# A change to a kernel

A Trainium2 kernel in Tile. Each change is traced through the code before it is run; then its result is given, and at the end why.

## The inputs

From the reference program:

~~~python
D_MODEL = 2048
BATCH = 1
SEQ = 256
DEPTH = 1
D_MIX = D_MODEL
A_HEADS = 4
A_HEAD_DIM = 128
A_VDIM = 2 * A_HEAD_DIM
A_WIDTH = A_HEADS * A_VDIM
Q_BLOCK = 128
M_HEADS = 4
M_QK_DIM = 128
M_VDIM = 256
M_WIDTH = M_HEADS * M_VDIM
M_CHUNK = 128
CONV_K = 4
GATE_CAP = 15.0
D_FF = 256 * ((8 * D_MODEL // 3 + 255) // 256)
EPS = 1e-6
SPLIT_SIZES = [
    A_HEADS * 2 * A_HEAD_DIM,
    A_HEADS * 2 * A_HEAD_DIM,
    A_WIDTH,
    M_HEADS * M_QK_DIM,
    M_HEADS * M_QK_DIM,
    M_WIDTH,
    M_WIDTH,
    M_HEADS,
    M_HEADS,
]
N_IN = sum(SPLIT_SIZES)
kernel_name = 'hymba_style_diffattn_mlstm_macaron'
_drawn_inputs = setup_inputs
def setup_inputs(seed: int = 0) -> dict:
    key = jax.random.key(seed)
    ks = jax.random.split(key, 24)
    f32 = jnp.float32
    def nrm(k, shape, scale):
        return jax.random.normal(k, shape, f32) * scale
    def gain(k, shape):
        return 1.0 + 0.02 * jax.random.normal(k, shape, f32)
    f_bias = jnp.linspace(3.0, 6.0, M_HEADS, dtype=f32)[None, :] + nrm(ks[13], (DEPTH, M_HEADS), 0.1)
    return {
        'x': nrm(ks[0], (BATCH, SEQ, D_MODEL), 1.0),
        'ffn1_norm': gain(ks[1], (DEPTH, D_MODEL)),
        'ffn1_w_gate': nrm(ks[2], (DEPTH, D_MODEL, D_FF), D_MODEL ** -0.5),
        'ffn1_w_up': nrm(ks[3], (DEPTH, D_MODEL, D_FF), D_MODEL ** -0.5),
        'ffn1_w_down': nrm(ks[4], (DEPTH, D_FF, D_MODEL), D_FF ** -0.5),
        'mix_norm': gain(ks[5], (DEPTH, D_MODEL)),
        'w_in': nrm(ks[6], (DEPTH, D_MODEL, N_IN), D_MODEL ** -0.5),
        'lam_q1': nrm(ks[7], (DEPTH, A_HEAD_DIM), 0.1),
        'lam_k1': nrm(ks[8], (DEPTH, A_HEAD_DIM), 0.1),
        'lam_q2': nrm(ks[9], (DEPTH, A_HEAD_DIM), 0.1),
        'lam_k2': nrm(ks[10], (DEPTH, A_HEAD_DIM), 0.1),
        'attn_head_norm': gain(ks[11], (DEPTH, A_HEADS, A_VDIM)),
        'conv_w': nrm(ks[12], (DEPTH, CONV_K, 1, 2 * M_HEADS * M_QK_DIM), CONV_K ** -0.5),
        'conv_b': nrm(ks[14], (DEPTH, 2 * M_HEADS * M_QK_DIM), 0.01),
        'b_igate': nrm(ks[15], (DEPTH, M_HEADS), 0.1),
        'b_fgate': f_bias,
        'mlstm_head_norm': gain(ks[16], (DEPTH, M_HEADS, M_VDIM)),
        'w_out': nrm(ks[17], (DEPTH, D_MIX, D_MODEL), D_MIX ** -0.5),
        'ffn2_norm': gain(ks[18], (DEPTH, D_MODEL)),
        'ffn2_w_gate': nrm(ks[19], (DEPTH, D_MODEL, D_FF), D_MODEL ** -0.5),
        'ffn2_w_up': nrm(ks[20], (DEPTH, D_MODEL, D_FF), D_MODEL ** -0.5),
        'ffn2_w_down': nrm(ks[21], (DEPTH, D_FF, D_MODEL), D_FF ** -0.5),
        'final_norm': gain(ks[22], (D_MODEL,)),
    }
def setup_inputs(seed=0):
    import zlib
    import numpy as np
    out = dict(_drawn_inputs(seed))
    spreads = {}
    factors = {'ffn1_norm': 5.133,
     'mix_norm': 2.869,
     'lam_k1': 3.802,
     'lam_q2': 3.709,
     'attn_head_norm': 142.518,
     'conv_b': 64.0,
     'b_igate': 200.0,
     'mlstm_head_norm': 188.994,
     'ffn2_norm': 28.343,
     'final_norm': 22.564}
    for name, (base, spread) in spreads.items():
        noise = np.random.default_rng([zlib.crc32(name.encode()), seed]).standard_normal(out[name].shape)
        drawn = base * np.exp(spread * noise) if base else spread * noise
        out[name] = __import__('jax').numpy.asarray(drawn.astype(out[name].dtype))
    for name, factor in factors.items():
        out[name] = (out[name] * factor).astype(out[name].dtype)
    return out
~~~

## The kernel

This version passes the check below. Parts that the changes do not touch are left out, as marked.

~~~python
import functools
import math
from contextlib import ExitStack
import concourse.bass as bass
import concourse.tile as tile
from concourse import mybir
from concourse._compat import with_exitstack
F32 = mybir.dt.float32
F32R = mybir.dt.float32r
BF16 = mybir.dt.bfloat16
AF = mybir.ActivationFunctionType
ALU = mybir.AluOpType
AX = mybir.AxisListType
PSUM = bass.MemoryType.PSUM
P = 128
D = 2048
S = 256
NT = S // P
KD = D // P
F = 5632
KF = F // P
CW = 512
NH = 4
DK = 128
VD = 256
EPS = 1e-6
CAP = 15.0
LAM_INIT = 0.8 - 0.6 * math.exp(0.0)
NEG = -1.0e30
UK = 2
NP = 4
PARTS = (4, 4, 3)
LK = 4
AHEAD = 400
XLATE = 75
WARM = 10
FLUSH = 3
G_FFN1, G_MIX, G_FFN2, G_CW, G_CB, G_ATT, G_ML = 0, 16, 32, 48, 80, 88, 96
N_PAR = 104
@with_exitstack
def tile_trunk_layer(ctx: ExitStack, tc: tile.TileContext, x, xt, par, bias_if, lamv, fnorm,
                     wg1, wu1, wd1, wqk0, wqk1, wqk2, win, wout, wg2, wu2, wd2, out):
    nc = tc.nc
    const = ctx.enter_context(tc.tile_pool(name="const", bufs=1))
    big = ctx.enter_context(tc.tile_pool(name="big", bufs=1))
    slots = ctx.enter_context(tc.tile_pool(name="slots", bufs=22))
    work = ctx.enter_context(tc.tile_pool(name="work", bufs=8))
    wr = ctx.enter_context(tc.tile_pool(name="wr", bufs=4))
    wrp = ctx.enter_context(tc.tile_pool(name="wrp", bufs=3))
    wsp = ctx.enter_context(tc.tile_pool(name="wsp", bufs=4))
    small = ctx.enter_context(tc.tile_pool(name="small", bufs=2))
    ps_acc = ctx.enter_context(tc.tile_pool(name="ps_acc", bufs=6, space=PSUM))
    ps_tr = ctx.enter_context(tc.tile_pool(name="ps_tr", bufs=2, space=PSUM))
    wqk = [wqk0, wqk1, wqk2]
    uid = [0]
    def nm(s):
        uid[0] += 1
        return f"{s}_{uid[0]}"
    prm = const.tile([P, N_PAR], F32, name="prm")
    nc.scalar.dma_start(prm, par)
    zeros = work.tile([P, CW], BF16, tag="w", name="zeros")
    nc.vector.memset(zeros, 0.0)
    touch = const.tile([1, 2], F32, name="touch")
    nc.vector.memset(touch, 0.0)
    nc.scalar.copy(touch[:, 0:1], touch[:, 1:2])
    warm = ps_tr.tile([P, CW], F32, tag="tr", name="warm")
    for _ in range(WARM):
        nc.tensor.matmul(warm, zeros[:, 0:P], zeros, start=True, stop=True)
    ident = const.tile([P, P], F32, name="ident")
    nc.gpsimd.memset(ident, 0.0)
    nc.gpsimd.affine_select(out=ident, in_=ident, compare_op=ALU.not_equal, fill=1.0, base=0,
                            pattern=[[-1, P]], channel_multiplier=1)
    ones = const.tile([P, P], F32, name="ones")
    nc.gpsimd.memset(ones, 1.0)
    upper = const.tile([P, P], F32, name="upper")
    nc.gpsimd.affine_select(out=upper, in_=ones, compare_op=ALU.is_ge, fill=0.0, base=0,
                            pattern=[[1, P]], channel_multiplier=-1)
    mhalf = const.tile([P, 8], F32, name="mhalf")
    nc.gpsimd.memset(mhalf, -0.5)
    ident_b = const.tile([P, P], BF16, name="ident_b")
    nc.vector.tensor_copy(ident_b, ident)
    mask_qk = const.tile([P, P], BF16, name="mask_qk")
# ... lines 83 to 85 left out
    mask_kq = const.tile([P, P], BF16, name="mask_kq")
# ... lines 87 to 89 left out
    nsel = const.tile([NH, NH, P], F32, name="nsel")
    nc.vector.tensor_scalar(nsel, ident[0:NH, 0:NH].unsqueeze(2).to_broadcast([NH, NH, P]),
                            -1.0, None, op0=ALU.mult)
    xres = big.tile([P, NT, D], F32, name="xres")
    def split_gain(src, gcol, hi, lo):
        nc.scalar.activation(hi, src, AF.Copy, scale=prm[:, gcol:gcol + 1])
        nc.vector.scalar_tensor_tensor(lo, src, prm[:, gcol:gcol + 1], hi.bitcast(F32),
                                       op0=ALU.mult, op1=ALU.subtract)
    def split(src, hi, lo):
        nc.scalar.copy(hi, src)
        nc.vector.tensor_tensor(out=lo, in0=src, in1=hi.bitcast(F32), op=ALU.subtract)
    def pair_tiles(pool, tag, shape):
        return (pool.tile(shape, F32R, tag=tag + "h", name=nm(tag + "h")),
                pool.tile(shape, F32R, tag=tag + "l", name=nm(tag + "l")))
    def load_w(src, pieces):
        raw = wr.tile([P, LK, src.shape[2]], F32, tag="raw", name=nm("raw"))
        with tc.high_priority(offset=AHEAD):
            o = 0
            for n in pieces:
                nc.sync.dma_start(raw[:, o:o + n, :], src[:, o:o + n, :])
                o += n
        return raw
    def split_w(raw, pieces):
        hi, lo = pair_tiles(wsp, "w", list(raw.shape))
        with tc.high_priority(offset=AHEAD):
            o = 0
            for n in pieces:
                split(raw[:, o:o + n, :], hi[:, o:o + n, :], lo[:, o:o + n, :])
                o += n
        return hi, lo
    def mm3(acc, lh, ll, rh, rl, first, last, on=False):
        nc.tensor.matmul(acc, lh, rh, start=first, stop=False, skip_group_check=on)
        nc.tensor.matmul(acc, lh, rl, start=False, stop=False, skip_group_check=on)
        nc.tensor.matmul(acc, ll, rh, start=False, stop=last, skip_group_check=on)
    def halves(xp, k, hb):
        if ("pair", k // 2) in xp:
            xh, xl = xp["pair", k // 2]
            i = 2 * (k % 2) + hb
            return xh[:, i, :], xl[:, i, :]
        xh, xl = xp[k // 4]
        sl = slice(hb * P, (hb + 1) * P)
        return xh[:, k % 4, sl], xl[:, k % 4, sl]
    pending = []
    def flush():
        for f in pending:
            f()
        pending.clear()
    def linear(xp, w, nk, last_units=1, ahead=None, in_pieces=False, w0=0):
        n = w.shape[3]
        accs = [ps_acc.tile([P, CW], F32, tag="acc", name=nm("acc"))[:, 0:n] for _ in range(NT)]
        def products(hb, u, rh, rl):
            for t in range(UK):
                k = u * UK + t
                mm3(accs[hb], *halves(xp, k, hb), rh[:, t, :], rl[:, t, :], k == 0, k == nk - 1)
        nu = nk // UK
        tail = []
        for u in range(nu):
            if u == FLUSH:
                flush()
            if ahead is not None and u % 2 == 0:
                ahead(u)
                ahead(u + 1)
            o = u * UK % LK
            if o == 0:
                raw = load_w(w[w0 + u * UK // LK],
                             (LK,) if not in_pieces else (UK, UK) if u else (1, 1, UK))
            rh, rl = split_w(raw[:, o:o + UK, :], (1, 1) if u == 0 and in_pieces else (UK,))
            products(0, u, rh, rl)
            if u < nu - last_units:
                products(1, u, rh, rl)
            else:
                tail.append((u, rh, rl))
        for t in tail:
            products(1, *t)
        return accs
    def rsq(ssum, n, div, name):
        v = small.tile([P, n], F32, tag="rsq_v", name=nm("rsqv"))
        nc.vector.tensor_scalar(v, ssum, 1.0 / div, EPS, op0=ALU.mult, op1=ALU.add)
        r = small.tile([P, n], F32, tag=name, name=nm(name))
        nc.gpsimd.tensor_tensor(out=r, in0=v, in1=mhalf[:, 0:n], op=ALU.pow)
        return r
    def square_sum(src, acc, scale=1.0):
        j = small.tile([P, CW], BF16, tag="junk", name=nm("junk"), bufs=1)
        nc.scalar.activation(j[:, 0:src.shape[-1]], src, AF.Square, scale=scale, accum_out=acc)
    def finish_norm(parts):
        tot = small.tile([P, NT], F32, tag="tot", name=nm("tot"))
        nc.vector.tensor_reduce(out=tot, in_=parts, axis=AX.X, op=ALU.add)
        return rsq(tot, NT, float(D), "rstd")
    def chunk_to_xt(c, gbase, xp, pairs=False):
        if not pairs:
            hi, lo = (slots.tile([P, 4, S], F32R, tag="s", name=nm("xt")) for _ in range(2))
            xp[c] = (hi, lo)
        for j in range(0, 4, 2):
            tr = ps_tr.tile([P, 2, S], F32, tag="tr", name=nm("tr"))
# ... lines 184 to 196 left out
    A1, B1, A2, B2, S1, S2, S3, S4 = range(8)
    def gained(src, gcol):
        g = slots.tile([P, 8, P], F32, tag="s", name=nm("xg"))
        for i in range(2):
            nc.scalar.activation(g[:, 2 * i:2 * i + 2, :].rearrange("p a b -> p (a b)"), src[:, i, :],
                                 AF.Copy, scale=prm[:, gcol + i:gcol + i + 1])
        return g
    def sum_tiles(xp, pair):
        xp["pair", pair] = tuple(slots.tile([P, 8, P], F32R, tag="s", name=nm("xs")) for _ in range(2))
        return xp["pair", pair]
    def sums(g):
        for o, a, b, op in ((S1, B1, B2, ALU.subtract), (S3, A1, B1, ALU.subtract),
                            (S2, S1, A1, ALU.subtract), (S4, A2, S2, ALU.add)):
            nc.vector.tensor_tensor(out=g[:, o, :], in0=g[:, a, :], in1=g[:, b, :], op=op)
    def residual(accs, c, scale, parts):
        for hb in range(NT):
            xs = xres[:, hb, c * CW:(c + 1) * CW]
            nc.vector.scalar_tensor_tensor(xs, accs[hb], scale, xs, op0=ALU.mult, op1=ALU.add)
            if parts is not None:
                square_sum(xs, parts[:, hb, c:c + 1])
    def hid_transposes(hs, hi, lo):
        for j in range(0, 4, 2):
            tr = ps_tr.tile([P, 2, S], F32, tag="tr", name=nm("tr"))
            for i in range(2):
                for hb in range(NT):
                    nc.tensor.transpose(tr[:, i, hb * P:(hb + 1) * P],
                                        hs[hb][:, (j + i) * P:(j + i + 1) * P], ident)
            split(tr, hi[:, j:j + 2, :], lo[:, j:j + 2, :])
    def wk(name):
        return work.tile([P, CW], F32, tag="w", name=nm(name))
    def gate(src, r):
        s = wk("sg")
        nc.scalar.activation(s, src, AF.Silu, scale=r)
        return s
    def gated(src, r, s):
        h = wk("hv")
        nc.vector.scalar_tensor_tensor(h, src, r, s, op0=ALU.mult, op1=ALU.mult)
        return h
    def soon(extra=40):
        return tc.high_priority(offset=AHEAD + extra)
    def paired(xp, wa, wb, nk, after_a):
        def bank():
            return ps_acc.tile([P, CW], F32, tag="acc", name=nm("acc"))
        def prod(acc, x, xi, w, wi, first, last, on=False):
            mm3(acc, x[0][:, xi, :], x[1][:, xi, :], w[0][:, wi, :], w[1][:, wi, :], first, last, on)
        def part(src, dst, i):
            split(src, dst[0][:, i, :], dst[1][:, i, :])
        def plain(w, k, accs, firsts, lasts, ons, hbs=(0, 1)):
            raw = wrp.tile([P, UK, CW], F32, tag="rawp", name=nm("rawp"))
            with tc.high_priority(offset=AHEAD):
                nc.sync.dma_start(raw, w[k // LK][:, k % LK:k % LK + UK, :])
            rh, rl = split_w(raw, (UK,))
            for hb in hbs:
                for t in range(UK):
                    mm3(accs[hb], *halves(xp, k + t, hb), rh[:, t, :], rl[:, t, :],
                        firsts[hb] and t == 0, lasts and t == UK - 1, ons[hb])
        raws = []
        n11, n21, p1, p7, p5, p6 = (bank() for _ in range(6))
        last = NP - 1
        late = None
        def late_p6(j, w, i):
            prod(p6, xp["pair", j], S2, w, i, j == 0, j == last)
        for j in range(NP):
            if j == 1:
                flush()
            x, k = xp["pair", j], 2 * j
            plain(wa, 2 * NP + k, (n11, n21), (j == 0,) * 2, False, (False,) * 2)
            raw = wr.tile([P, 4, CW], F32, tag="raw", name=nm("raw"))
            raws.append(raw)
            with tc.high_priority(offset=AHEAD):
                nc.sync.dma_start(raw[:, 0:2, :], wa[k // LK][:, k % LK:k % LK + 2, :])
                nc.sync.dma_start(raw[:, 2:4, :], wb[k // LK][:, k % LK:k % LK + 2, :])
                e = pair_tiles(wsp, "w", [P, 2, CW])
                part(raw[:, 0, :], e, 0)
                if late is not None:
                    part(late[:, 0, :], e, 1)
                    nc.gpsimd.dma_start(late[:, 0, :], late[:, 1, :], accum_op=ALU.add)
                nc.vector.tensor_tensor(out=raw[:, 0:4:2, :], in0=raw[:, 0:4:3, :],
                                        in1=raw[:, 2:3, :].to_broadcast([P, 2, CW]), op=ALU.add)
                f = pair_tiles(wsp, "w", [P, 2, CW])
                split(raw[:, 0:4:2, :], *f)
                nc.vector.tensor_tensor(out=raw[:, 0, :], in0=raw[:, 0, :], in1=raw[:, 3, :], op=ALU.add)
            prod(p1, x, A1, e, 0, j == 0, j == last)
            if late is not None:
                late_p6(j - 1, e, 1)
            prod(p7, x, S3, f, 1, j == 0, j == last)
            prod(p5, x, S1, f, 0, j == 0, j == last)
            late = raw
        with tc.high_priority(offset=AHEAD):
            e = pair_tiles(wsp, "w", [P, 2, CW])
            part(late[:, 0, :], e, 1)
            nc.gpsimd.dma_start(late[:, 0, :], late[:, 1, :], accum_op=ALU.add)
        late_p6(last, e, 1)
        u1, u2, u3, v = wk("u1"), wk("u2"), wk("u3"), wk("v")
        with soon():
            nc.scalar.copy(u1, p1)
            nc.vector.tensor_tensor(out=u2, in0=p6, in1=u1, op=ALU.add)
            nc.vector.tensor_tensor(out=u3, in0=p7, in1=u2, op=ALU.add)
            nc.vector.tensor_tensor(out=v, in0=p5, in1=u3, op=ALU.subtract)
        n12, n22 = p5, bank()
        def second(j):
            with tc.high_priority(offset=AHEAD):
                t = pair_tiles(wsp, "w", [P, 2, CW])
                split(raws[j][:, 0:2, :], *t)
            prod(n11, xp["pair", j], A2, t, 1, False, j == last)
            prod(n21, xp["pair", j], B2, t, 0, False, j == last)
        def third(j0):
            with tc.high_priority(offset=AHEAD):
                t = pair_tiles(wsp, "w", [P, 2, CW])
                for i in range(2):
                    part(raws[j0 + i][:, 3, :], t, i)
            for i in range(2):
                prod(n12, xp["pair", j0 + i], S4, t, i, False, False, True)
        def up(i, hbs=(0, 1)):
            plain(wb, 2 * NP + 2 * i, (n12, n22), (False, i == 0), i == NP - 1, (True, False), hbs)
        second(0)
        second(1)
        up(0)
        third(0)
        second(2)
        up(1)
        second(3)
        with soon():
            nc.vector.tensor_tensor(out=u1, in0=n11, in1=u1, op=ALU.add)
            nc.vector.tensor_tensor(out=u3, in0=n21, in1=u3, op=ALU.add)
            after_a([u1, u3])
        third(2)
        up(2)
        up(3)
        with soon():
            nc.vector.tensor_tensor(out=u2, in0=n12, in1=u2, op=ALU.subtract)
            nc.vector.tensor_tensor(out=v, in0=n22, in1=v, op=ALU.add)
        return [u2, v]
    def hidden(xp, rstd, wg, wu, chunks, first=None):
        hid = []
        for c in chunks:
            if c == 0 and first is not None:
                ag = linear(xp, wg[c], KD, ahead=first, in_pieces=True)
                r = rstd()
                sg = [gate(ag[hb], r[:, hb:hb + 1]) for hb in range(NT)]
                au = linear(xp, wu[c], KD)
            else:
                sg = []
                r = rstd()
                au = paired(xp, wg[c], wu[c], KD,
                            lambda ag: sg.extend(gate(ag[hb], r[:, hb:hb + 1]) for hb in range(NT)))
            with soon():
                hs = [gated(au[hb], r[:, hb:hb + 1], sg[hb]) for hb in range(NT)]
            hi = slots.tile([P, 4, S], F32R, tag="s", name=nm("hidh"))
            lo = slots.tile([P, 4, S], F32R, tag="s", name=nm("hidl"))
            pending.append(functools.partial(hid_transposes, hs, hi, lo))
            hid.append((hi, lo))
        return hid
    def ffn(xp, rstd, wg, wu, wd, finish, first=None):
        done = 0
        for part, n in enumerate(PARTS):
            hid = hidden(xp, rstd, wg, wu, range(done, done + n), first)
            for c in range(4):
                finish(c, functools.partial(linear, dict(enumerate(hid)), wd[c], n * 4, w0=done), part,
                       part == len(PARTS) - 1)
            done += n
    xp1 = {}
    gs = []
    def load_xt(u):
        k = u * UK
        c, o = k // 4, k % 4
        raw = slots.tile([P, UK, S], F32, tag="s", name=nm("xraw"))
        with tc.high_priority(offset=AHEAD):
            nc.sync.dma_start(raw, xt[:, k:k + UK, :])
            if u < NP:
                hi, lo = sum_tiles(xp1, u)
                for t in range(UK):
                    sl = slice(2 * t, 2 * t + 2)
                    split_gain(raw[:, t, :], G_FFN1 + k + t, hi[:, sl, :].rearrange("p a b -> p (a b)"),
                               lo[:, sl, :].rearrange("p a b -> p (a b)"))
                gs.append((raw, u, hi, lo))
            else:
                if o == 0:
                    xp1[c] = tuple(slots.tile([P, 4, S], F32R, tag="s", name=nm("xt")) for _ in range(2))
                hi, lo = xp1[c]
                for t in range(UK):
                    split_gain(raw[:, t, :], G_FFN1 + k + t, hi[:, o + t, :], lo[:, o + t, :])
        if u >= KD // UK - NP:
            raw, u0, hi, lo = gs.pop(0)
            g = gained(raw, G_FFN1 + u0 * UK)
            sums(g)
            split(g[:, 4:8, :], hi[:, 4:8, :], lo[:, 4:8, :])
        if u >= KD // UK - NT:
            hb = u - (KD // UK - NT)
            with tc.high_priority(offset=AHEAD - XLATE):
                nc.sync.dma_start(xres[:, hb, :], x[hb * P:(hb + 1) * P, :])
    parts1 = small.tile([P, NT, 4], F32, tag="parts", name="parts1")
    r1 = {}
    def rstd1():
        if not r1:
            for hb in range(NT):
                for c in range(4):
                    square_sum(xres[:, hb, c * CW:(c + 1) * CW], parts1[:, hb, c:c + 1])
            r1[0] = finish_norm(parts1)
        return r1[0]
    def mixt(shape, dt=F32, name="mx"):
        if math.prod(shape[1:]) <= 2 * (VD + 1):
            return work.tile(shape, dt, tag="w", name=nm(name))
        return slots.tile(shape, dt, tag="s", name=nm(name))
    parts2 = small.tile([P, NT, 4], F32, tag="parts", name="parts2")
    xp2 = {}
    def finish1(c, product, part, last):
        accs = product()
        residual(accs, c, 0.5, parts2 if last else None)
        if last:
            pending.append(functools.partial(chunk_to_xt, c, G_MIX, xp2))
    ffn(xp1, rstd1, wg1, wu1, wd1, finish1, first=load_xt)
    bif = const.tile([P, 8], F32, name="bif")
# ... lines 410 to 413 left out
    lsum = const.tile([P, 2], F32, name="lsum")
    nc.vector.tensor_reduce(out=lsum, in_=lv[:, 0:2, :], axis=AX.X, op=ALU.add)
    lexp = const.tile([P, 2], F32, name="lexp")
    nc.scalar.activation(lexp, lsum, AF.Exp)
    nlam = const.tile([P, 1], F32, name="nlam")
    nc.vector.tensor_tensor(out=nlam, in0=lexp[:, 1:2], in1=lexp[:, 0:1], op=ALU.subtract)
    nc.vector.tensor_scalar(nlam, nlam, -LAM_INIT, None, op0=ALU.add)
    gatt = const.tile([P, 8], F32, name="gatt")
    nc.vector.tensor_scalar(gatt, prm[:, G_ATT:G_ATT + 8], 1.0 - LAM_INIT, None, op0=ALU.mult)
    rm = {}
    def rstd2():
        if not rm:
            rm[0] = finish_norm(parts2)
        return rm[0]
    def evac(accs, dst):
        r = rstd2()
        for hb in range(NT):
            nc.scalar.activation(dst[hb], accs[hb], AF.Copy, scale=r[:, hb:hb + 1])
    def col_transposes(srcs, nct):
        t = mixt([P, nct, S], name="colT")
        def run():
            for j in range(0, nct, 2):
                tr = ps_tr.tile([P, 2, S], F32, tag="tr", name=nm("tr"))
                for i in range(2):
                    for hb in range(NT):
                        nc.tensor.transpose(tr[:, i, hb * P:(hb + 1) * P],
                                            srcs[hb][:, (j + i) * P:(j + i + 1) * P], ident)
                nc.scalar.copy(t[:, j:j + 2, :], tr)
        pending.append(run)
        return t
    def proj_T(c):
        accs = linear(xp2, win[c], KD)
        t = mixt([P, NT, CW], name="pj")
        evac(accs, [t[:, hb, :] for hb in range(NT)])
        return col_transposes([t[:, hb, :] for hb in range(NT)], 4)
    def conv_silu(src, i0):
        acc = mixt([P, NH, S], name="cv")
        for h in range(NH):
# ... lines 452 to 463 left out
    gp = const.tile([P, NT, 8], F32, name="gp")
    done = 0
    for c, w in enumerate(wqk):
        accs = linear(xp2, w, KD)
# ... lines 468 to 476 left out
        def run(t=t, nct=nct, done=done):
            for j in range(nct):
                i = done + j
                tr = ps_tr.tile([P, S], F32, tag="tr", name=nm("tr"))
                for hb in range(NT):
                    nc.tensor.transpose(tr[:, hb * P:(hb + 1) * P], t[:, hb, j * P:(j + 1) * P], ident)
                nc.scalar.copy(mT[i // NH][:, i % NH, :], tr)
# ... lines 484 to 488 left out
    def ct(shape, name):
        return const.tile(shape, F32, name=name)
# ... lines 491 to 515 left out
    mb = ps_acc.tile([P, CW], F32, tag="acc", name="mb")
# ... lines 517 to 529 left out
    mg = ps_acc.tile([P, CW], F32, tag="acc", name="mg")
    for hb in range(NT):
# ... lines 532 to 547 left out
    mm = ps_acc.tile([P, CW], F32, tag="acc", name="mmc")
    for hb in range(NT):
# ... lines 550 to 560 left out
        accs = linear(xp2, win[j], KD)
        for hb in range(NT):
# ... lines 563 to 568 left out
    for h in range(NH):
        rr = ps_acc.tile([P, CW], F32, tag="acc", name=nm("rr"))
# ... lines 571 to 578 left out
        st = ps_acc.tile([P, CW], F32, tag="acc", name=nm("st"))
# ... lines 580 to 583 left out
    def proj_tok(c0):
        ts = [mixt([P, 2, CW], name="pt") for _ in range(NT)]
        for j in range(2):
            accs = linear(xp2, win[c0 + j], KD)
            evac(accs, [ts[hb][:, j, :] for hb in range(NT)])
        return [t.rearrange("p a b -> p (a b)") for t in ts]
    den8 = ct([P, NT, NH], "den8")
    hms = [mixt([P, NH, VD], name="hm") for _ in range(NT)]
    for h in range(NH):
        for hb in range(NT):
            ps = ps_acc.tile([P, CW], F32, tag="acc", name=nm("num"))
# ... lines 595 to 609 left out
    for hb in range(NT):
# ... lines 611 to 623 left out
    for h in range(NH):
        q, k, o = qT[h // 2], kT[h // 2], 2 * (h % 2)
        mx = small.tile([P, 4], F32, tag="amx", name=nm("amx"))
        sm = small.tile([P, 4], F32, tag="asm", name=nm("asm"))
        e = mixt([P, 2, 3 * P], name="aexp")
        for hb in range(NT):
            n = (hb + 1) * P
            ps = ps_acc.tile([P, 2, S], F32, tag="acc", name=nm("sc"))
# ... lines 632 to 644 left out
        for hb in range(NT):
            n = (hb + 1) * P
            nl = small.tile([P, 1], F32, tag="nl", name=nm("nl"))
# ... lines 648 to 652 left out
        tr = ps_tr.tile([P, CW], F32, tag="tr", name=nm("tr"))
# ... lines 654 to 658 left out
    yT = []
    def y_tiles():
        yT.append((mixt([P, 4, S], F32R, "yh"), mixt([P, 4, S], F32R, "yl")))
        return yT[-1]
    def y_transposes(halves, kt, gain):
        hi, lo = yT[kt // 4]
        tr = ps_tr.tile([P, 2, S], F32, tag="tr", name=nm("tr"))
# ... lines 666 to 676 left out
    for h in range(NH):
        if h % 2 == 0:
            y_tiles()
        ps = ps_acc.tile([P, NT, VD], F32, tag="acc", name=nm("av"))
# ... lines 681 to 684 left out
        ss = small.tile([P, NT], F32, tag="ssa", name=nm("ssa"))
        for hb in range(NT):
# ... lines 687 to 689 left out
        for hb in range(NT):
            nc.vector.tensor_scalar(y[:, hb, :], ps[:, hb, :], ra[:, hb:hb + 1], None, op0=ALU.mult)
        pending.append(functools.partial(y_transposes, [y[:, hb, :] for hb in range(NT)], 2 * h, gatt))
    r = rstd2()
    for j in range(2):
        accs = linear(xp2, win[8 + j], KD)
        y_tiles()
        sg = mixt([P, NT, CW], name="og")
        for hb in range(NT):
            nc.scalar.activation(sg[:, hb, :], accs[hb], AF.Sigmoid, scale=r[:, hb:hb + 1])
        for i in range(2):
            h = 2 * j + i
            y = mixt([P, NT, VD], name="yb")
            for hb in range(NT):
                n = hb * NH + h
                nc.vector.scalar_tensor_tensor(y[:, hb, :], hms[hb][:, h, :], fm[:, n:n + 1],
                                               sg[:, hb, i * VD:(i + 1) * VD],
                                               op0=ALU.mult, op1=ALU.mult)
            pending.append(functools.partial(y_transposes, [y[:, hb, :] for hb in range(NT)], 8 + 2 * h,
                                             prm[:, G_ML:G_ML + 8]))
    parts3 = small.tile([P, NT, 4], F32, tag="parts", name="parts3")
    xp3 = {}
    for c in range(4):
        accs = linear(yT, wout[c], KD)
        residual(accs, c, 1.0, parts3)
        pending.append(functools.partial(chunk_to_xt, c, G_FFN2, xp3, c < NP // 2))
    r3 = {}
    def rstd3():
        if not r3:
            r3[0] = finish_norm(parts3)
        return r3[0]
    fn = []
    parts4 = [small.tile([P, 4], F32, tag=f"parts4{hb}", name=f"parts4{hb}") for hb in range(NT)]
    def store(hb):
        tot = small.tile([P, 1], F32, tag="tot4", name=nm("tot"))
        nc.vector.tensor_reduce(out=tot, in_=parts4[hb], axis=AX.X, op=ALU.add)
        r = rsq(tot, 1, float(D), "rstd4")
        for c in (1, 0, 3, 2):
            xs = xres[:, hb, c * CW:(c + 1) * CW]
            if c == 0 or c == 2:
                nc.scalar.activation(xs, xs, AF.Copy, scale=r)
            elif c == 1:
                nc.vector.tensor_scalar(xs, xs, r, None, op0=ALU.mult)
            else:
                nc.vector.scalar_tensor_tensor(xs, xs, r, fn[1][:, 1, :], op0=ALU.mult, op1=ALU.mult)
            (nc.sync if c % 2 else nc.scalar).dma_start(out[hb * P:(hb + 1) * P, c * CW:(c + 1) * CW], xs)
    def finish2(c, product, part, last):
        if not last:
            residual(product(), c, 0.5, None)
            return
        if not fn:
            fn.extend(slots.tile([P, 2, CW], F32, tag="s", name=nm("fn")) for _ in range(2))
            for i in range(2):
                nc.scalar.dma_start(fn[i], fnorm[i * 1024:(i + 1) * 1024].partition_broadcast(P))
        accs = product(last_units=3 if c == 3 else 1)
        for hb in range(NT):
            xs = xres[:, hb, c * CW:(c + 1) * CW]
            nc.vector.scalar_tensor_tensor(xs, accs[hb], 0.5, xs, op0=ALU.mult, op1=ALU.add)
            square_sum(xs, parts4[hb][:, c:c + 1])
            if c < 3:
                nc.vector.tensor_tensor(out=xs, in0=xs, in1=fn[c // 2][:, c % 2, :], op=ALU.mult)
            else:
                store(hb)
    ffn(xp3, rstd3, wg2, wu2, wd2, finish2)
def kernel(**inputs):
    import numpy as np
    import concourse.bacc as bacc
    from concourse.bass_utils import run_bass_kernel_spmd
    a = {k: np.asarray(v) for k, v in inputs.items()}
    def chunks(w, cw=CW):
        k, n = w.shape
        return np.ascontiguousarray(
            w.reshape(k // (LK * P), LK, P, n // cw, cw).transpose(3, 0, 2, 1, 4))
    x = np.ascontiguousarray(a["x"][0])
    win = a["w_in"][0]
    rows = [a["ffn1_norm"][0].reshape(16, P), a["mix_norm"][0].reshape(16, P),
            a["ffn2_norm"][0].reshape(16, P), a["conv_w"][0].reshape(32, P),
            a["conv_b"][0].reshape(8, P), a["attn_head_norm"][0].reshape(8, P),
            a["mlstm_head_norm"][0].reshape(8, P)]
    arrays = {
        "x": x,
        "xt": np.ascontiguousarray(x.reshape(S, KD, P).transpose(2, 1, 0)),
        "par": np.ascontiguousarray(np.concatenate(rows, axis=0).T),
        "bias_if": np.concatenate([a["b_igate"][0], a["b_fgate"][0]]),
        "lamv": np.concatenate([a["lam_q1"][0], a["lam_q2"][0], a["lam_k1"][0], a["lam_k2"][0]]),
        "fnorm": np.ascontiguousarray(a["final_norm"]),
        "wg1": chunks(a["ffn1_w_gate"][0]),
        "wu1": chunks(a["ffn1_w_up"][0]),
        "wd1": chunks(a["ffn1_w_down"][0]),
        "wqk0": chunks(np.concatenate([win[:, 6144:], win[:, 3072:3456]], axis=1), 392)[0],
        "wqk1": chunks(win[:, 3456:3840], 384)[0],
        "wqk2": chunks(win[:, 3840:4096], 256)[0],
        "win": chunks(np.concatenate([win[:, 4096:5120], win[:, 0:3072], win[:, 5120:6144]], axis=1)),
        "wout": chunks(a["w_out"][0]),
        "wg2": chunks(a["ffn2_w_gate"][0]),
        "wu2": chunks(a["ffn2_w_up"][0]),
        "wd2": chunks(a["ffn2_w_down"][0]),
    }
    nc = bacc.Bacc("TRN2", target_bir_lowering=False, num_devices=1)
    feed, args = {}, []
    for name, v in arrays.items():
        feed[f"in_{name}_dram"] = v
        args.append(nc.dram_tensor(f"in_{name}_dram", v.shape, mybir.dt.from_np(v.dtype),
                                   kind="ExternalInput").ap())
    args.append(nc.dram_tensor("out_0_dram", (S, D), F32, kind="ExternalOutput").ap())
    with tile.TileContext(nc) as tc:
        tile_trunk_layer(tc, *args)
    r = run_bass_kernel_spmd(nc, [feed], core_ids=[0])
    return r.results[0]["out_0_dram"].reshape(1, S, D)
~~~

## The check

Each version is built for the chip and then run in the instruction-level simulator with its race detector on. The run must end, and the outputs must be finite and agree with the reference within bounds. A version can fail by a data race, a semaphore race, a deadlock, NaN or inf, wrong values, a read of memory that it has not written, or a refusal by the build. The simulator fills memory that was never written with NaN and refuses most reads of bytes that still belong to an earlier tile. Tile gives a tile its slot at its first write; tiles of one tag take their slots in the order in which the code first writes them, while other ready work may be reordered; a deadlock over slots is found when the kernel is built.

## Change 1, to the kernel above

~~~diff
--- before.py
+++ after.py
@@ -34,6 +34,7 @@
 AHEAD = 400
 XLATE = 75
 WARM = 10
+LAST_UNITS = 3
 FLUSH = 3
 G_FFN1, G_MIX, G_FFN2, G_CW, G_CB, G_ATT, G_ML = 0, 16, 32, 48, 80, 88, 96
 N_PAR = 104
@@ -134,9 +135,9 @@
         for f in pending:
             f()
         pending.clear()
-    def linear(xp, w, nk, last_units=1, ahead=None, in_pieces=False, w0=0):
+    def units(accs, xp, w, nk, last_units=1, ahead=None, in_pieces=False, w0=0):
         n = w.shape[3]
-        accs = [ps_acc.tile([P, CW], F32, tag="acc", name=nm("acc"))[:, 0:n] for _ in range(NT)]
+        accs += [ps_acc.tile([P, CW], F32, tag="acc", name=nm("acc"))[:, 0:n] for _ in range(NT)]
         def products(hb, u, rh, rl):
             for t in range(UK):
                 k = u * UK + t
@@ -159,8 +160,15 @@
                 products(1, u, rh, rl)
             else:
                 tail.append((u, rh, rl))
+            if u < nu - 1:
+                yield
         for t in tail:
             products(1, *t)
+        yield
+    def linear(xp, w, nk, **kw):
+        accs = []
+        for _ in units(accs, xp, w, nk, **kw):
+            pass
         return accs
     def rsq(ssum, n, div, name):
         v = small.tile([P, n], F32, tag="rsq_v", name=nm("rsqv"))
@@ -234,126 +242,139 @@
         return h
     def soon(extra=40):
         return tc.high_priority(offset=AHEAD + extra)
-    def paired(xp, wa, wb, nk, after_a):
-        def bank():
-            return ps_acc.tile([P, CW], F32, tag="acc", name=nm("acc"))
-        def prod(acc, x, xi, w, wi, first, last, on=False):
-            mm3(acc, x[0][:, xi, :], x[1][:, xi, :], w[0][:, wi, :], w[1][:, wi, :], first, last, on)
-        def part(src, dst, i):
-            split(src, dst[0][:, i, :], dst[1][:, i, :])
-        def plain(w, k, accs, firsts, lasts, ons, hbs=(0, 1)):
+    def bank():
+        return ps_acc.tile([P, CW], F32, tag="acc", name=nm("acc"))
+    class Paired:
+        def __init__(self, xp, wa, wb, nk):
+            self.xp, self.wa, self.wb, self.nk = xp, wa, wb, nk
+            self.raws = []
+        def prod(self, acc, j, xi, w, wi, first, last, on=False):
+            xh, xl = self.xp["pair", j]
+            mm3(acc, xh[:, xi, :], xl[:, xi, :], w[0][:, wi, :], w[1][:, wi, :], first, last, on)
+        def first(self):
+            self.p1, self.p6, self.p7, self.p5 = (bank() for _ in range(4))
+            for j in range(NP):
+                k = 2 * j
+                raw = wr.tile([P, 4, CW], F32, tag="raw", name=nm("raw"))
+                self.raws.append(raw)
+                at, end = j == 0, j == NP - 1
+                with tc.high_priority(offset=AHEAD):
+                    nc.sync.dma_start(raw[:, 0:2, :], self.wa[k // LK][:, k % LK:k % LK + 2, :])
+                    nc.sync.dma_start(raw[:, 2:4, :], self.wb[k // LK][:, k % LK:k % LK + 2, :])
+                    f = pair_tiles(wsp, "w", [P, 2, CW])
+                    sums = f[1].bitcast(F32)
+                    nc.vector.tensor_tensor(out=sums, in0=raw[:, 0:4:3, :],
+                                            in1=raw[:, 2:3, :].to_broadcast([P, 2, CW]), op=ALU.add)
+                    nc.vector.tensor_tensor(out=raw[:, 2, :], in0=sums[:, 0, :], in1=raw[:, 3, :], op=ALU.add)
+                    e = pair_tiles(wsp, "w", [P, 2, CW])
+                    split(sums, *f)
+                    split(raw[:, 0:3:2, :], *e)
+                self.prod(self.p5, j, S1, f, 0, at, end)
+                self.prod(self.p7, j, S3, f, 1, at, end)
+                self.prod(self.p1, j, A1, e, 0, at, end)
+                self.prod(self.p6, j, S2, e, 1, at, end)
+                with tc.high_priority(offset=AHEAD):
+                    nc.gpsimd.dma_start(raw[:, 2, :], raw[:, 1, :], accum_op=ALU.add)
+                yield
+        def combine(self):
+            u1, u2, u3 = wk("u1"), wk("u2"), wk("u3")
+            p1, p5, p6, p7 = self.p1, self.p5, self.p6, self.p7
+            with soon():
+                nc.scalar.copy(u1, p1)
+                nc.vector.tensor_tensor(out=u2, in0=p6, in1=u1, op=ALU.add)
+                nc.vector.tensor_tensor(out=p7, in0=p7, in1=u2, op=ALU.add)
+                nc.scalar.copy(u3, p7)
+                nc.vector.tensor_tensor(out=p6, in0=p5, in1=u3, op=ALU.subtract)
+                nc.vector.tensor_tensor(out=p5, in0=p5, in1=u2, op=ALU.subtract)
+        def plain(self, w, i, accs):
+            k = 2 * NP + UK * i
             raw = wrp.tile([P, UK, CW], F32, tag="rawp", name=nm("rawp"))
             with tc.high_priority(offset=AHEAD):
                 nc.sync.dma_start(raw, w[k // LK][:, k % LK:k % LK + UK, :])
             rh, rl = split_w(raw, (UK,))
-            for hb in hbs:
+            for hb in range(NT):
                 for t in range(UK):
-                    mm3(accs[hb], *halves(xp, k + t, hb), rh[:, t, :], rl[:, t, :],
-                        firsts[hb] and t == 0, lasts and t == UK - 1, ons[hb])
-        raws = []
-        n11, n21, p1, p7, p5, p6 = (bank() for _ in range(6))
-        last = NP - 1
-        late = None
-        def late_p6(j, w, i):
-            prod(p6, xp["pair", j], S2, w, i, j == 0, j == last)
-        for j in range(NP):
-            if j == 1:
-                flush()
-            x, k = xp["pair", j], 2 * j
-            plain(wa, 2 * NP + k, (n11, n21), (j == 0,) * 2, False, (False,) * 2)
-            raw = wr.tile([P, 4, CW], F32, tag="raw", name=nm("raw"))
-            raws.append(raw)
-            with tc.high_priority(offset=AHEAD):
-                nc.sync.dma_start(raw[:, 0:2, :], wa[k // LK][:, k % LK:k % LK + 2, :])
-                nc.sync.dma_start(raw[:, 2:4, :], wb[k // LK][:, k % LK:k % LK + 2, :])
-                e = pair_tiles(wsp, "w", [P, 2, CW])
-                part(raw[:, 0, :], e, 0)
-                if late is not None:
-                    part(late[:, 0, :], e, 1)
-                    nc.gpsimd.dma_start(late[:, 0, :], late[:, 1, :], accum_op=ALU.add)
-                nc.vector.tensor_tensor(out=raw[:, 0:4:2, :], in0=raw[:, 0:4:3, :],
-                                        in1=raw[:, 2:3, :].to_broadcast([P, 2, CW]), op=ALU.add)
-                f = pair_tiles(wsp, "w", [P, 2, CW])
-                split(raw[:, 0:4:2, :], *f)
-                nc.vector.tensor_tensor(out=raw[:, 0, :], in0=raw[:, 0, :], in1=raw[:, 3, :], op=ALU.add)
-            prod(p1, x, A1, e, 0, j == 0, j == last)
-            if late is not None:
-                late_p6(j - 1, e, 1)
-            prod(p7, x, S3, f, 1, j == 0, j == last)
-            prod(p5, x, S1, f, 0, j == 0, j == last)
-            late = raw
-        with tc.high_priority(offset=AHEAD):
-            e = pair_tiles(wsp, "w", [P, 2, CW])
-            part(late[:, 0, :], e, 1)
-            nc.gpsimd.dma_start(late[:, 0, :], late[:, 1, :], accum_op=ALU.add)
-        late_p6(last, e, 1)
-        u1, u2, u3, v = wk("u1"), wk("u2"), wk("u3"), wk("v")
-        with soon():
-            nc.scalar.copy(u1, p1)
-            nc.vector.tensor_tensor(out=u2, in0=p6, in1=u1, op=ALU.add)
-            nc.vector.tensor_tensor(out=u3, in0=p7, in1=u2, op=ALU.add)
-            nc.vector.tensor_tensor(out=v, in0=p5, in1=u3, op=ALU.subtract)
-        n12, n22 = p5, bank()
-        def second(j):
-            with tc.high_priority(offset=AHEAD):
-                t = pair_tiles(wsp, "w", [P, 2, CW])
-                split(raws[j][:, 0:2, :], *t)
-            prod(n11, xp["pair", j], A2, t, 1, False, j == last)
-            prod(n21, xp["pair", j], B2, t, 0, False, j == last)
-        def third(j0):
-            with tc.high_priority(offset=AHEAD):
-                t = pair_tiles(wsp, "w", [P, 2, CW])
+                    mm3(accs[hb], *halves(self.xp, k + t, hb), rh[:, t, :], rl[:, t, :],
+                        False, k + t == self.nk - 1, True)
+        def second(self):
+            n11, n21, n12 = self.p1, self.p7, self.p5
+            def bare(j):
+                with tc.high_priority(offset=AHEAD):
+                    t = pair_tiles(wsp, "w", [P, 2, CW])
+                    split(self.raws[j][:, 1:3, :], *t)
+                self.prod(n11, j, A2, t, 0, False, False, True)
+                self.prod(n21, j, B2, t, 1, False, False, True)
+            def upper(j0):
+                with tc.high_priority(offset=AHEAD):
+                    t = pair_tiles(wsp, "w", [P, 2, CW])
+                    for i in range(2):
+                        split(self.raws[j0 + i][:, 3, :], t[0][:, i, :], t[1][:, i, :])
                 for i in range(2):
-                    part(raws[j0 + i][:, 3, :], t, i)
-            for i in range(2):
-                prod(n12, xp["pair", j0 + i], S4, t, i, False, False, True)
-        def up(i, hbs=(0, 1)):
-            plain(wb, 2 * NP + 2 * i, (n12, n22), (False, i == 0), i == NP - 1, (True, False), hbs)
-        second(0)
-        second(1)
-        up(0)
-        third(0)
-        second(2)
-        up(1)
-        second(3)
-        with soon():
-            nc.vector.tensor_tensor(out=u1, in0=n11, in1=u1, op=ALU.add)
-            nc.vector.tensor_tensor(out=u3, in0=n21, in1=u3, op=ALU.add)
-            after_a([u1, u3])
-        third(2)
-        up(2)
-        up(3)
-        with soon():
-            nc.vector.tensor_tensor(out=u2, in0=n12, in1=u2, op=ALU.subtract)
-            nc.vector.tensor_tensor(out=v, in0=n22, in1=v, op=ALU.add)
-        return [u2, v]
-    def hidden(xp, rstd, wg, wu, chunks, first=None):
+                    self.prod(n12, j0 + i, S4, t, i, False, False, True)
+            bare(0)
+            self.plain(self.wa, 0, (n11, n21))
+            flush()
+            bare(1)
+            upper(0)
+            self.plain(self.wa, 1, (n11, n21))
+            bare(2)
+            self.plain(self.wa, 2, (n11, n21))
+            bare(3)
+            upper(2)
+            self.plain(self.wa, 3, (n11, n21))
+            return [n11, n21]
+        def third(self):
+            for i in range(NP):
+                self.plain(self.wb, i, (self.p5, self.p6))
+                yield
+    def weave(main, other, n):
+        for _ in main:
+            for _ in range(n):
+                next(other, None)
+        for _ in other:
+            pass
+    def hidden(xp, rstd, wg, wu, chunks, other, first=None):
         hid = []
+        def inner(ag, au):
+            r = rstd()
+            sg = [gate(ag[hb], r[:, hb:hb + 1]) for hb in range(NT)]
+            hi = slots.tile([P, 4, S], F32R, tag="s", name=nm("hidh"))
+            lo = slots.tile([P, 4, S], F32R, tag="s", name=nm("hidl"))
+            hid.append((hi, lo))
+            def end():
+                with soon():
+                    hs = [gated(au[hb], r[:, hb:hb + 1], sg[hb]) for hb in range(NT)]
+                pending.append(functools.partial(hid_transposes, hs, hi, lo))
+            return end
         for c in chunks:
             if c == 0 and first is not None:
-                ag = linear(xp, wg[c], KD, ahead=first, in_pieces=True)
-                r = rstd()
-                sg = [gate(ag[hb], r[:, hb:hb + 1]) for hb in range(NT)]
-                au = linear(xp, wu[c], KD)
-            else:
-                sg = []
-                r = rstd()
-                au = paired(xp, wg[c], wu[c], KD,
-                            lambda ag: sg.extend(gate(ag[hb], r[:, hb:hb + 1]) for hb in range(NT)))
-            with soon():
-                hs = [gated(au[hb], r[:, hb:hb + 1], sg[hb]) for hb in range(NT)]
-            hi = slots.tile([P, 4, S], F32R, tag="s", name=nm("hidh"))
-            lo = slots.tile([P, 4, S], F32R, tag="s", name=nm("hidl"))
-            pending.append(functools.partial(hid_transposes, hs, hi, lo))
-            hid.append((hi, lo))
+                ag, au = linear(xp, wg[c], KD, ahead=first, in_pieces=True), []
+                other = (units(au, xp, wu[c], KD), inner(ag, au), 2)
+                continue
+            p = Paired(xp, wg[c], wu[c], KD)
+            stream, end, n = other
+            weave(p.first(), stream, n)
+            p.combine()
+            end()
+            other = (p.third(), inner(p.second(), (p.p5, p.p6)), 1)
+        for _ in other[0]:
+            pass
+        other[1]()
         return hid
-    def ffn(xp, rstd, wg, wu, wd, finish, first=None):
+    def ffn(xp, rstd, wg, wu, wd, finish, other, first=None):
         done = 0
         for part, n in enumerate(PARTS):
-            hid = hidden(xp, rstd, wg, wu, range(done, done + n), first)
+            hid = hidden(xp, rstd, wg, wu, range(done, done + n), other, first)
+            last = part == len(PARTS) - 1
             for c in range(4):
-                finish(c, functools.partial(linear, dict(enumerate(hid)), wd[c], n * 4, w0=done), part,
-                       part == len(PARTS) - 1)
+                accs = []
+                stream = units(accs, dict(enumerate(hid)), wd[c], n * 4, w0=done,
+                               last_units=LAST_UNITS if c == 3 and last else 1)
+                other = (stream, functools.partial(finish, c, accs, last), n // 2)
+                if last or c < 3:
+                    for _ in stream:
+                        pass
+                    other[1]()
             done += n
     xp1 = {}
     gs = []
@@ -400,12 +421,11 @@
         return slots.tile(shape, dt, tag="s", name=nm(name))
     parts2 = small.tile([P, NT, 4], F32, tag="parts", name="parts2")
     xp2 = {}
-    def finish1(c, product, part, last):
-        accs = product()
+    def finish1(c, accs, last):
         residual(accs, c, 0.5, parts2 if last else None)
         if last:
             pending.append(functools.partial(chunk_to_xt, c, G_MIX, xp2))
-    ffn(xp1, rstd1, wg1, wu1, wd1, finish1, first=load_xt)
+    ffn(xp1, rstd1, wg1, wu1, wd1, finish1, None, first=load_xt)
     bif = const.tile([P, 8], F32, name="bif")
     nc.scalar.dma_start(bif, bias_if.partition_broadcast(P))
     lv = mixt([P, 4, P], name="lv")
@@ -709,10 +729,16 @@
                                              prm[:, G_ML:G_ML + 8]))
     parts3 = small.tile([P, NT, 4], F32, tag="parts", name="parts3")
     xp3 = {}
-    for c in range(4):
-        accs = linear(yT, wout[c], KD)
+    def finish_out(c, accs):
         residual(accs, c, 1.0, parts3)
         pending.append(functools.partial(chunk_to_xt, c, G_FFN2, xp3, c < NP // 2))
+    for c in range(4):
+        accs = []
+        stream = units(accs, yT, wout[c], KD)
+        if c < 3:
+            for _ in stream:
+                pass
+            finish_out(c, accs)
     r3 = {}
     def rstd3():
         if not r3:
@@ -733,15 +759,14 @@
             else:
                 nc.vector.scalar_tensor_tensor(xs, xs, r, fn[1][:, 1, :], op0=ALU.mult, op1=ALU.mult)
             (nc.sync if c % 2 else nc.scalar).dma_start(out[hb * P:(hb + 1) * P, c * CW:(c + 1) * CW], xs)
-    def finish2(c, product, part, last):
+    def finish2(c, accs, last):
         if not last:
-            residual(product(), c, 0.5, None)
+            residual(accs, c, 0.5, None)
             return
         if not fn:
             fn.extend(slots.tile([P, 2, CW], F32, tag="s", name=nm("fn")) for _ in range(2))
             for i in range(2):
                 nc.scalar.dma_start(fn[i], fnorm[i * 1024:(i + 1) * 1024].partition_broadcast(P))
-        accs = product(last_units=3 if c == 3 else 1)
         for hb in range(NT):
             xs = xres[:, hb, c * CW:(c + 1) * CW]
             nc.vector.scalar_tensor_tensor(xs, accs[hb], 0.5, xs, op0=ALU.mult, op1=ALU.add)
@@ -750,7 +775,7 @@
                 nc.vector.tensor_tensor(out=xs, in0=xs, in1=fn[c // 2][:, c % 2, :], op=ALU.mult)
             else:
                 store(hb)
-    ffn(xp3, rstd3, wg2, wu2, wd2, finish2)
+    ffn(xp3, rstd3, wg2, wu2, wd2, finish2, (stream, functools.partial(finish_out, 3, accs), 2), None)
 def kernel(**inputs):
     import numpy as np
     import concourse.bacc as bacc
~~~

### Trace

1. The diff, in order.
 - `LAST_UNITS = 3` is a new constant.
 - `linear` becomes the generator `units(accs, ...)`, which extends a caller's list with two `ps_acc` banks and yields once per unit. A thin `linear` drains it.
 - `paired` becomes class `Paired` with `first`, `combine`, `second` and `third`. It touches tags `raw` (pool `wr`), `rawp` (`wrp`), `wh`/`wl` (`wsp`), `w` (`work`) and four banks p1, p5, p6, p7.
 - `weave` interleaves two generators.
 - `hidden` and `ffn` carry an `other` triple (stream, end, count).
 - `finish1`, `finish2` and the `wout` loop take ready `accs`. The fourth `wout` product is deferred into the second FFN.
 - No pool's `bufs` changes.

2. `Paired.first`, algebra. With raw = (a0, a1, b0, b1), `raw[:, 0:4:3, :]` plus broadcast `raw[:, 2:3, :]` gives a0+b0 and b1+b0 in `sums`. Next, `raw[:, 2, :]` becomes a0+b0+b1. Then `split(raw[:, 0:3:2, :], *e)` gives e0 = a0 and e1 = a0+b0+b1. The products S1·f0, S3·f1, A1·e0 and S2·e1 are those of the old p5, p7, p1 and p6. The accumulating DMA adds a1 into row 2, so `raws[j][:, 1:3, :]` holds a1 and a0+a1+b0+b1. `bare` pairs these with A2 and B2, as the old `second` did with indices 1 and 0. The values agree.

3. Is it harmful that `sums` is a bitcast of `f[1]`, which `split(sums, *f)` then overwrites? The copy to `f[0]` reads it first. The subtraction reads and writes the same elements at the same addresses, and the two hang together by tile dependencies. The last write of `f[1]` before the matmul is the F32R output of `split`. Inside `first` the name `sums` is a local, so the function `sums` that `load_xt` calls is untouched.

4. `combine`. Each VectorE instruction has one PSUM input: p6 with u1, p7 with u2, p5 with u3, p5 with u2. The Trainium skill's PSUM page states that a VectorE instruction may take at most one tensor input from PSUM. The old outputs were n11+u1, n21+u3, n12−u2 and n22+(p5−u3). The new code seeds p7 = p7+u2, p6 = p5−u3 and p5 = p5−u2, and p1 keeps itself. Does a later `start=False` matmul add to those seeds? The same page says VectorE writes leave the written bits alone and that a matmul adds where the bit is set. The `at` products set the bits over all 512 columns and 128 partitions of each bank, and no other `start=True` falls in those banks before the tiles die. The adds hold.

5. `units` and `weave`, counted. For nk = 16, nu = 8. Yields come after u = 0..6, plus one after the tail: 8. `first` yields NP = 4 times and `weave` takes n = 2 each, so 8 steps. `accs +=` extends the caller's list, so `au` in `inner` is filled before `end()` reads it.

6. Ordering of `xp3`. Chunks 0 and 1 are flushed inside `wout` streams c = 1 and c = 2, so the pair entries should exist before `first` runs on `xp3` (the body of `chunk_to_xt` is partly left out). Chunk 2 is flushed at u = 3 of the deferred stream. Chunk 3 is queued by `end()` and flushed in `second` after `plain(self.wa, 0, ...)`, which needs only k = 8, 9. `rstd()` runs after `p.second()`, hence after the last residual fills `parts3`. No missing entry appears.

7. PSUM banks: four from `first` and two from the stream make six, the size of `ps_acc`. `ag`'s two banks go back after the gates. These depend on `rstd1`, whose inputs are the `x` loads, so nothing later is waited on.

8. Pool `wr`, tag `raw`, `bufs=4`. The old `paired` kept four `raw` tiles (`raws`) and used `wrp` for everything else, so 4 of 4 slots sufficed. What does the new interleaving put on this tag? `first` writes one tile per trip, A0..A3. The woven stream calls `load_w`, which does `raw = wr.tile([P, LK, src.shape[2]], F32, tag="raw", ...)` whenever `u * UK % LK` is 0, at u = 0, 2, 4, 6: L0..L3.

9. First weave by hand, at chunk c = 1 of FFN 1, where `other = (units(au, xp, wu[c], KD), inner(ag, au), 2)`:
 - j = 0: A0, then u = 0, 1 with L0. Two slots are held.
 - j = 1: A1, then u = 2, 3 with L1. L0 is freed once u = 1 is split.
 - j = 2: A2 takes a freed slot. u = 4, 5 use L2, after L1 is freed.
 - j = 3: A3 takes the slot of a freed L. Held now, once L2 goes: A0, A1, A2, A3, which is 4 of 4.
 - u = 6: 12 % 4 = 0, so L3 needs a fifth slot.

10. Can any A be released before L3 is written? Each A is read later by `split(self.raws[j][:, 1:3, :], *t)` in `bare` and by `split(self.raws[j0 + i][:, 3, :], ...)` in `upper`. Both stand in `second`, after the weave, `combine` and `end`. The earliest release is A0's, after `bare(0)` and `upper(0)`.

11. Could the scheduler run `bare(0)` and `upper(0)` ahead of u = 6, since their data depend only on `first`? Their targets are `pair_tiles(wsp, "w", ...)`, tags `wh` and `wl`. The code writes the pairs for u = 6 and u = 7 on those same tags before `bare(0)`'s pair. Tiles of one tag are first written in code order, so `bare(0)`'s pair waits for that of u = 6. That pair reads L3, L3 waits for a slot of tag `raw`, and the slot waits for A0's last reader. The cycle is closed: L3 → A0's release → `bare(0)`/`upper(0)` → pair of u = 6 → L3. High priority changes only preference among ready work, so it opens nothing.

12. Other weaves, briefly. Where the stream is `third`, loads go through `rawp`, so those are free of this. The down-projection with n = 4 (nk = 16, two steps per trip) and the deferred `wout` stream repeat the same eight `raw` tiles and the same cycle. Pool `work` holds at most sg 2, u 3 and hv 2, seven of eight. `slots` holds 12 + 8 of 22.

13. Weighing. The algebra, PSUM seeding and generator counts stand. The slot cycle on tag `raw` with four buffers is independent of timing and is first met at chunk 1 of the first FFN. A deadlock over slots is found while the kernel is built, before any value is computed. The forecast is a deadlock.

Verdict before the run: it deadlocks (chance of passing: 4 in 100).

### Result

The version deadlocked.

~~~text
DeadlockException: Deadlock detected!
Tile rawp_136_793 (needed by I-794, InstDMACopy from kernel.py::293) is waiting for a slot of tag 'rawp' of pool 'wrp' (bufs=3); all of that tag's slots are held by rawp_115_671, rawp_124_725, rawp_129_753.
Tile raw_103_614 (needed by I-615, InstDMACopy from kernel.py::110) is waiting for a slot of tag 'raw' of pool 'wr' (bufs=4); all of that tag's slots are held by raw_66_406, raw_78_468, raw_88_528, raw_98_588.
If the tiles on a line above must be live at the same time, raise bufs= for their tag or give some of them another tag.
  line 820, in kernel: with tile.TileContext(nc) as tc:
~~~

## Trying a fix

Steps 9 to 11 found this: `raw_103_614` is L3 at `load_w`, and `raw_66_406`, `raw_78_468`, `raw_88_528`, `raw_98_588` are A0 to A3. The line on `rawp_136_793`, held by three plain tiles, follows from it. Woven streams need staging outside `raw`; `wrp` suits `third` already.

~~~diff
--- before.py
+++ after.py
@@ -104,5 +104,5 @@
                 pool.tile(shape, F32R, tag=tag + "l", name=nm(tag + "l")))
     def load_w(src, pieces):
-        raw = wr.tile([P, LK, src.shape[2]], F32, tag="raw", name=nm("raw"))
+        raw = wrp.tile([P, UK, src.shape[2]], F32, tag="rawp", name=nm("rawp"))
         with tc.high_priority(offset=AHEAD):
             o = 0
@@ -152,8 +152,7 @@
                 ahead(u + 1)
             o = u * UK % LK
-            if o == 0:
-                raw = load_w(w[w0 + u * UK // LK],
-                             (LK,) if not in_pieces else (UK, UK) if u else (1, 1, UK))
-            rh, rl = split_w(raw[:, o:o + UK, :], (1, 1) if u == 0 and in_pieces else (UK,))
+            pieces = (1, 1) if u == 0 and in_pieces else (UK,)
+            raw = load_w(w[w0 + u * UK // LK][:, o:o + UK, :], pieces)
+            rh, rl = split_w(raw, pieces)
             products(0, u, rh, rl)
             if u < nu - last_units:
~~~

Tag `raw` now carries only the four tiles of `Paired`, each last read before the next chunk writes its own. Each `rawp` tile is split at once, so three slots suffice, and all slot waits point backward in code order. No pool grows. The six banks stay exactly filled. The risk left is what the deadlock hid: the `bitcast` sums written into an F32R tile, and the seeded PSUM banks. Chance of passing: 84 in 100.

The patched version was refused by the build.

~~~text
DOES NOT COMPILE: [INTERNAL_ERROR] [NCC_INLA001] Unhandled exception with message: === BIR verification failed ===
Reason: Instruction output is consumed by FP32r matmult I-424 but is not rounded to FP32r
Instruction: I-415
Opcode: TensorTensor
Instruction Source: (TensorTensor: I-415)Source Kernel "kernel:"File "kernel.py",line 265
Output index: 0
Argument AP:
Access Pattern: [[1024,128],[1,1024]]
Offset: 0
Memory Location: {wl_72_414}@SB<0,211008>(128x4096)#Internal DebugInfo: <wl_72_414||[128, 2, 512]>
[cut]
~~~

### A second try, on top of the first

The build now gets past slot allocation: the first fault is gone, and one that it hid shows. Line 265 of `kernel.py`, instruction I-415, is a TensorTensor whose output covers all 1024 elements of `wl_72_414`, the `f[1]` of a `pair_tiles` pair. Only `sums = f[1].bitcast(F32)` and the addition below it write an `l` tile as plain F32. Matmul I-424 reads that tile as FP32r. The later subtraction in `split(sums, *f)` overwrites every element with F32R output, yet the verifier still refuses the earlier unrounded write; step 3 weighed only values and order. The message is cut after its `Memory Location` line. The other printed bitcasts, `hi.bitcast(F32)`, are only read. The sums need F32 storage: a `rawp` tile has exactly the shape [P, 2, CW], and no pool grows.

~~~diff
--- before.py
+++ after.py
@@ -262,5 +262,5 @@
                     nc.sync.dma_start(raw[:, 2:4, :], self.wb[k // LK][:, k % LK:k % LK + 2, :])
                     f = pair_tiles(wsp, "w", [P, 2, CW])
-                    sums = f[1].bitcast(F32)
+                    sums = wrp.tile([P, UK, CW], F32, tag="rawp", name=nm("rawp"))
                     nc.vector.tensor_tensor(out=sums, in0=raw[:, 0:4:3, :],
                                             in1=raw[:, 2:3, :].to_broadcast([P, 2, CW]), op=ALU.add)
~~~

Every writer of `f[0]` and `f[1]` is now an F32R output of `split`, so the verifier's ground is gone. The sums tile is last read by `split(sums, *f)` in its own trip, before the woven stream writes its next `rawp` tile; three slots still suffice and all waits stay backward. Space is unchanged. Left open are the numerical results, the seeded banks and the race detector, none of which has been reached yet. Chance of passing: 86 in 100.

The patched version passed the check.

The pass confirms that moving the `units` loads to `rawp` opens the slot cycle, and that F32 storage for `sums` satisfies the build; the patched version was not run on a chip. Both faults are cured for the check. The second edit changes no value: `split` already overwrote `f[1]` with rounded output, so this edit meets the verifier's demand and corrects nothing that the matmul would have read. Given up are the in-place sums and the four-row staging tiles of every `units` stream, including drained ones, where no slot cycle had required it.

## Why change 1 failed

A slot is free only after its tile's last reader, and tiles of one tag are first written in code order. Before the change, `paired` held its four `raw` tiles alone: its other weights came through `wrp`, and no `linear` ran inside it. `weave` broke that protection by running a stream that loads on the same tag before `second` has released anything.

The second fault has a rule of its own. The build asks that an instruction whose output an FP32r matmul consumes rounds it to FP32r, and here it refused an F32 write through a `bitcast` even though `split` rewrites the same elements before the matmul. The old `paired` kept its sums in F32 `raw` rows, so nothing but the F32R outputs of `split` ever entered a `wsp` tile.

On a chip. The build stops while the instructions are being ordered, so no program exists and nothing reaches a chip.

The trace in hindsight. The forecast of a deadlock was right, and steps 8 to 11 decided it: four held `raw` tiles, a fifth asked for at u = 6, and the release blocked behind the pair of u = 6. Step 12 cleared `rawp` of a fault of its own, and its line in the message follows from the `raw` cycle.

The deadlock hid a second refusal. Step 3 asked whether the in-place `sums` harms the values and the order, and answered that; it did not ask whether the build accepts an unrounded write into a tile that an FP32r matmul reads. The patched version keeps the algebra of step 2 and the PSUM seeds of step 4, and it passed with them. Step 6 rested partly on left-out lines of `chunk_to_xt`; the pass shows no missing entry.

To carry over. When a change interleaves two instruction streams that draw on one pool tag, count the tiles held until after the interleaving plus the next one asked for against `bufs`, then check whether the holder's last reader must wait for the waiter, through data or through the order of first writes on this or another tag. When a change reuses an F32R tile as scratch, check every write into it, not only the last before the matmul.
